# A change to a kernel

A Trainium2 kernel in raw Bass. Each change is traced through the code before it is run; then its result is given, and at the end why.

## The inputs

From the reference program:

~~~python
D_MODEL = 1024
BATCH = 1
SEQ = 256
DEPTH = 2
CHUNK = 64
N_MIXERS = 2
N_A_LAYERS = (DEPTH + 1) // 2
N_B_LAYERS = DEPTH // 2
EPS = 1e-6
RET_HEADS = 4
RET_QK_DIM = D_MODEL // RET_HEADS
RET_V_DIM = 2 * RET_QK_DIM
RET_V_WIDTH = RET_HEADS * RET_V_DIM
RET_IN_WIDTH = 2 * D_MODEL + 2 * RET_V_WIDTH
ROPE_BASE = 10000.0
SGU_BLOCK = 128
SGU_GROUPS = 8
SGU_FFN = 6 * D_MODEL
SGU_HALF = SGU_FFN // 2
SGU_GROUP_DIM = SGU_HALF // SGU_GROUPS
PEER_HEADS = 8
PEER_NKEYS = 128
PEER_EXPERTS = PEER_NKEYS * PEER_NKEYS
PEER_KEY_DIM = 256
PEER_HALF = PEER_KEY_DIM // 2
PEER_TOPK = 16
PEER_TOKEN_BLOCK = 128
DEPTH_2 = 1
MEM_LEN = 256
ATT_WIDTH = D_MODEL // 2
HEAD_DIM = 64
N_ATT_HEADS = ATT_WIDTH // HEAD_DIM
CONV_WIDTH = D_MODEL - ATT_WIDTH
CONV_K = 3
DILATED_PATTERNS = ((128, 1), (512, 4), (2048, 16))
N_MEM_HEADS = 4
MEM_HEAD_DIM = D_MODEL // N_MEM_HEADS
D_FF = 4 * D_MODEL
NORM_EPS = 1e-6
NEG_INF = -1e30
IN_COLS = 3 * ATT_WIDTH + 3 * CONV_WIDTH
def setup_inputs(seed=0):
    out = dict(first_inputs(seed))
    for name, value in second_inputs(seed + 1).items():
        if name != "x":
            out[name + "_2"] = value
    return out
def setup_inputs(seed=0):
    import zlib
    import numpy as np
    out = dict(_drawn_inputs(seed))
    spreads = {}
    factors = {'sgu_b_in': 4.619,
     'sgu_ln_g': 4.043,
     'sgu_ln_b': 7.774,
     'g_mix_2': 3.757,
     'g_attn_out_2': 8.0,
     'g_conv_out_2': 8.0,
     'g_xattn_2': 8.0,
     'g_mem_2': 8.0,
     'g_mlp_2': 4.993,
     'g_final_2': 2.736}
    for name, (base, spread) in spreads.items():
        noise = np.random.default_rng([zlib.crc32(name.encode()), seed]).standard_normal(out[name].shape)
        drawn = base * np.exp(spread * noise) if base else spread * noise
        out[name] = __import__('jax').numpy.asarray(drawn.astype(out[name].dtype))
    for name, factor in factors.items():
        out[name] = (out[name] * factor).astype(out[name].dtype)
    return out
~~~

## The kernel

This version passes the check below. Parts that the changes do not touch are left out, as marked.

~~~python
# ... lines 1 to 3 stand in the diff
from concourse import mybir
F32 = mybir.dt.float32
F32R = mybir.dt.float32r
BF16 = mybir.dt.bfloat16
I32 = mybir.dt.int32
U32 = mybir.dt.uint32
ALU = mybir.AluOpType
ACT = mybir.ActivationFunctionType
AX_X = mybir.AxisListType.X
P = 128
D = 1024
S = 256
TT = S // P
KD = D // P
# ... lines 18 to 25 left out
PEER_HEADS = 8
TOPK = 16
NKEYS = 128
EXPERTS = NKEYS * NKEYS
PICKS = PEER_HEADS * TOPK
# ... lines 31 to 37 left out
RH = 4
BN = 512
BK = 4
ROW_SLOTS = 10
DOTS = 16
DIAGS = 4
# ... lines 44 to 49 stand in the diff
PI_SAFE = 3.1415925
NORM = {0: 0, 1: 1, 2: 2, 3: 3, 6: 4, 4: 5, 5: 6, 7: 7, 8: 8, 9: 9}
def matrices(w):
    out = [(("ada", l), w["ada_w"][l], 8, range(12)) for l in range(2)]
    out += [(("ret_in",), w["ret_w_in"][0], 8, range(12)), (("ret_out",), w["ret_w_out"][0], 16, range(2)),
            (("query", 0), w["peer_w_query"][0], 8, range(4)),
            (("sgu_v",), w["sgu_w_in"][0], 8, range(6, 12)), (("sgu_u",), w["sgu_w_in"][0], 8, range(6)),
            (("sgu_out",), w["sgu_w_out"][0], 24, range(2)),
            (("query", 1), w["peer_w_query"][1], 8, range(4)),
# ... lines 59 to 61 left out
            (("down",), w["w_down_2"], 32, range(2))]
    return out
def k_order(mat, kt):
# ... lines 65 to 79 stand in the diff
def sums_in_order():
    out = [("ada", l, c) for l in range(2) for c in range(12)]
    out += [("ret_in", c) for c in range(12)] + [("ret_y", h) for h in range(RET_HEADS)] + [("ret_out", c) for c in range(2)]
    out += [("query", 0, c) for c in range(4)] + [("peer", 0, t) for t in range(TT)]
    out += [("sgu_v", c) for c in range(6)] + [("sgu_u", c) for c in range(6)] + [("sgu_out", c) for c in range(2)]
    out += [("query", 1, c) for c in range(4)] + [("peer", 1, t) for t in range(TT)]
# ... lines 86 to 91 left out
def small_in_order():
    def turned(n):
        return [("hT", n, t, g) for t in range(TT) for g in range(2)]
# ... lines 95 to 104 stand in the diff
    out += turned(5) + [("attT", 0)]
    for h in range(HEADS):
        out += [("atto", h)] + ([("attT", h + 1)] if h + 1 < HEADS else []) + ([("conv_sq",)] if h == CONV_AT else [])
# ... lines 108 to 112 left out
def two_blocks(nc, w, out):
    MATS = matrices(w)
    blocks, first_block_of = [], {}
    for name, ap, kt, ns in MATS:
        for n in ns:
            first_block_of[name + (n,)] = len(blocks)
            for kb in k_order(name, kt):
                blocks.append(ap[kb * BK * P:(kb + 1) * BK * P, n * BN:(n + 1) * BN].rearrange("(k p) n -> p k n", p=P))
# ... lines 121 to 123 left out
    for (name, _, kt, ns) in MATS:
        for n in ns:
            label = name + (n - 6 if name == ("sgu_v",) else n,)
            last = first_block_of[name + (n,)] + kt // BK - 1
            ends_sum[last] = ("kv", n + 1) if name == ("mem_kv",) else ("sum", SUM[label] + 1)
# ... lines 129 to 135 stand in the diff
        def sb(name, shape, dt=F32):
            return ctx.enter_context(nc.sbuf_tensor(name, shape, dt))
        def sem(name):
# ... lines 139 to 142 left out
        ring = sb("ring", [P, R, BK, BN])
# ... lines 144 to 146 left out
        ring_low = nc.alloc_sbuf_tensor_at("ring_low", [P, R, BK, BN], F32R, offset=ring_base)
        high_base = (nc.sbuf_base + 31) // 32 * 32
        ring_high = sb("ring_high", [P, RH, BK, BN], F32R)
# ... lines 150 to 166 left out
        hT_high, hT_low = at("hT_high", 0, KD, S, dt=F32R), at("hT_low", 2048, KD, S, dt=F32R)
        hT = (hT_high, hT_low)
        m_row, m_gain = at("m_row", 0, 2, 6, D), at("m_gain", 16384, 4, D)
        c_high, c_low, c_full = at("c_high", 12288, KD, P, dt=F32R), at("c_low", 13312, KD, P, dt=F32R), at("c_full", 14336, KD, P)
        r_qT, r_kT = at("r_qT", 4096, KD, S), at("r_kT", 6144, KD, S)
# ... lines 172 to 175 left out
        r_turn, r_int = at("r_turn", 23552, S), at("r_int", 23808, S, dt=I32)
        r_pos, r_ang = at("r_pos", 24064, S, dt=I32), at("r_ang", 24320, S)
        p_s, p_qT, p_keysT = at("p_s", 4096, TT, 2048), at("p_qT", 18432, 2, 4, S), at("p_keysT", 20480, 16, P)
# ... lines 179 to 185 stand in the diff
        p_posf = at("p_posf", 22848, 2, TOPK)
        p_cand, p_best, p_at = at("p_cand", 22880, TOPK, TOPK), at("p_best", 23136, TOPK), at("p_at", 23152, TOPK, dt=U32)
        p_ij, p_ijf, p_eq = at("p_ij", 23168, 2, TOPK, dt=U32), at("p_ijf", 23200, 2, TOPK), at("p_eq", 23232, 2, 256)
        p_i, p_ef, p_d, p_e = (at("p_i", 23744, 2, TOPK), at("p_ef", 23776, TOPK), at("p_d", 23792, TOPK),
                               at("p_e", 23808, TOPK))
        p_idx, p_gate = at("p_idx", 23824, PICKS, dt=I32), at("p_gate", 23952, PICKS)
        p_z, p_dot, p_act, p_w = at("p_z", 24080, 8), at("p_dot", 24088, DOTS), at("p_act", 24104, DOTS), at("p_w", 24120, DOTS)
        p_iota, p_diag = at("p_iota", 24136, TOPK), at("p_diag", 24160, DIAGS, P)
# ... lines 194 to 198 left out
        m_h = nc.alloc_sbuf_tensor_at("m_h", [P, TT, D], F32, offset=mod_base)[:]
        m_kT = nc.alloc_sbuf_tensor_at("m_kT", [P, KD, S], F32, offset=mod_base + 8192)[:]
        m_v = nc.alloc_sbuf_tensor_at("m_v", [P, TT, D], F32, offset=mod_base)[:]
        m_row_gain = nc.alloc_sbuf_tensor_at("m_row_gain", [P, D], F32, offset=mod_base + 8192)[:]
# ... lines 203 to 206 left out
        b_mT = (at("b_m_high", 12296, KD, S, dt=F32R), at("b_m_low", 14344, KD, S, dt=F32R))
# ... lines 208 to 210 left out
        n_qT, n_p, n_pT = at("n_qT", 6144, KD, S), at("n_p", 8192, 2, TT, S), at("n_pT", 9216, 2, TT, S)
        n_oT = (at("n_o_high", 10240, KD, S, dt=F32R), at("n_o_low", 12288, KD, S, dt=F32R))
# ... lines 213 to 240 left out
        uv_in = [sem(f"uv_in{i}") for i in range(ROW_SLOTS)]
# ... lines 242 to 254 left out
        def own(eng, step):
            count, pending = [0], {}
            def did(ins, signal=step, value=None):
                if signal is step:
# ... lines 259 to 262 left out
            def settle():
                for signal, value in pending.values():
                    eng.wait_ge(signal, value)
                pending.clear()
            return did, settle
        def wait_block_free(eng, old):
            if old in ends_sum:
                which, value = ends_sum[old]
                eng.wait_ge(kv_ready if which == "kv" else sum_ready, value)
            else:
                eng.wait_ge(w_used, old + 1 - sum(e <= old for e in ends_sum))
        def block_after(mat, n):
            return min(mat_ends[mat + (n,)][0] + 2, limit - 1)
# ... lines 276 to 287 left out
        loads = [0] * ROW_SLOTS
        for l in range(2):
            for s in range(TT * PICKS):
                loads[SLOT[l][s]] += 1
                landed[l, s] = (uv_in[SLOT[l][s]], 16 * loads[SLOT[l][s]])
# ... lines 293 to 295 left out
        def _(sp):
            with nc.allow_non_contiguous_dma(reason="one vector of 1024"):
                sp.dma_start(col[:, 0:KD], w["c"][0].rearrange("(k p) -> p k", p=P)).then_inc(c_in, 16)
            for i in range(limit):
# ... lines 300 to 312 left out
        def _(pool):
            def load_gain(n, row):
                if n >= 2:
                    pool.wait_ge(gain_used, n - 1)
                pool.dma_start(gain[:, n % 2, :], bc(row, [P, D])).then_inc(gain_in[n % 2], 16)
            def gathers(l):
# ... lines 319 to 332 stand in the diff
                G = nc.gpsimd
                did, settle = own(pool, pool_step)
                pool.wait_ge(conv_in_ready, 1)
# ... lines 336 to 349 left out
            experts = w["peer_uv"].rearrange("l e a d -> (l e) (a d)")
# ... lines 351 to 367 left out
            pool.wait_ge(dot_ready, 2 * TT * PICKS)
            rows = (w["norm_final"], w["g_mix_2"], w["g_xattn_2"], w["g_mlp_2"], w["g_final_2"])
            for n, row in enumerate(rows):
                if n == 4:
                    convolution()
                load_gain(n, row.rearrange("(a d) -> a d", a=1))
        @block.tensor
        def _(pe):
            def open_sum(name):
                i = SUM[name]
                if i >= 3:
                    pe.wait_ge(sum_taken[i % 3], i // 3)
# ... lines 380 to 383 left out
            def split(i):
                pe.wait_ge(w_low, i + 1)
                return ring_high[:, high_at[i]], ring_low[:, i % R]
            def tile_of(lhs, k, t):
                return lhs[:, t, k, :] if len(lhs.shape) == 4 else lhs[:, k, t * P:(t + 1) * P]
            def rows_product(name, mat, n, lhs, kt, before=None):
                open_sum(name)
                acc = sum_of(name)
                order = k_order(mat, kt)
                for step, kb in enumerate(order):
                    if before:
                        before(kb)
                    high, low = split(first_block_of[mat + (n,)] + step)
                    for t in range(TT):
                        for k in range(BK):
                            kk = kb * BK + k
                            a_high, a_low = tile_of(lhs[0], kk, t), tile_of(lhs[1], kk, t)
                            for j, (a, b) in enumerate(((a_high, high), (a_high, low), (a_low, high))):
                                mm = nc.tensor.matmul(acc[:, t, :], a, b[:, k, :],
# ... lines 403 to 412 stand in the diff
                    high, low = split(i)
                    for nt in range(4):
                        for k in range(BK):
                            kk = kb * BK + k
                            n_tile = slice(nt * P, (nt + 1) * P)
                            for j, (a, b) in enumerate(((high, rhs[0]), (high, rhs[1]), (low, rhs[0]))):
                                mm = nc.tensor.matmul(acc[:, nt // 2, nt % 2 * S:(nt % 2 + 1) * S], a[:, k, n_tile], b[:, kk, :],
                                                      start=(kk == 0 and nt % 2 == 0 and j == 0), stop=(kk == kt - 1 and j == 2),
                                                      skip_group_check=True)
                    mm.then_inc(sum_ready if kb == kt // BK - 1 else w_used, 1)
            def turn_rows(n, h):
                for t in range(TT):
                    pe.wait_ge(h_ready, TT * NORM[n] + t + 1)
                    for g in range(2):
                        name = ("hT", n, t, g)
                        open_small(name)
                        for k in range(4):
                            mm = nc.tensor.transpose(small_of(name)[:, k * P:(k + 1) * P],
                                                     h[:, t, (4 * g + k) * P:(4 * g + k + 1) * P], ident[:])
                        mm.then_inc(small_ready, 1)
            def parts_of_hT(n):
                def wait(kb):
                    for t in range(TT):
                        pe.wait_ge(*taken_small(("hT", n, t, kb)))
                return wait
            def wait_hT(n):
                for t in range(TT):
                    for g in range(2):
                        pe.wait_ge(*taken_small(("hT", n, t, g)))
            def retention():
                for c in range(4):
                    columns_product(("ret_in", c), ("ret_in",), c, hT, before=parts_of_hT(0))
                for c in range(4, 12):
                    rows_product(("ret_in", c), ("ret_in",), c, hT, KD)
# ... lines 447 to 459 left out
                for h in range(RET_HEADS):
# ... lines 461 to 463 left out
                    open_sum(name)
# ... lines 465 to 479 left out
                def next_head(kb):
                    if kb + 1 < RET_HEADS:
                        turn_head(kb + 1)
                    for b in (2 * kb, 2 * kb + 1):
# ... lines 484 to 487 left out
            def peer(l):
                n = 1 + 2 * l
                turn_rows(n, p_h)
                def scores(c):
                    pe.wait_ge(keys_in, 16 * (l + 1))
                    pe.wait_ge(*taken_sum(("query", l, c)))
                    for t in range(TT):
                        name = ("scores", l, c, t)
                        open_small(name)
                        for q in range(4):
                            mm = nc.tensor.matmul(small_of(name)[:, q * P:(q + 1) * P], p_qT[:, c % 2, q, t * P:(t + 1) * P],
                                                  p_keysT[:, 4 * c + q, :], start=True, stop=True)
                        mm.then_inc(small_ready, 1)
# ... lines 501 to 517 stand in the diff
                    acc = sum_of(name)
# ... lines 519 to 526 stand in the diff
                        mm.then_inc(uv_used, 1)
                    if h == PEER_HEADS - 1:
                        pe.wait_ge(uv_used, (l * TT + t + 1) * PICKS)
                        pe.sem_inc(sum_ready, 1)
            def memory_block(c, kb):
                if c == 0 and kb == 0:
                    wait_hT(6)
                    last = max(i for i in SUM.values() if i < SUM[("peer", 1, 0)] and i % 3 == kv_pair)
                    pe.wait_ge(sum_taken[kv_pair], last // 3 + 1)
                if c and kb == 0:
                    pe.wait_ge(kv_taken, c)
                acc = pair[kv_pair]
                high, low = split(first_block_of[("mem_kv", c)] + kb)
                for k in range(BK):
                    kk = kb * BK + k
                    if c < 2:
                        for nt in range(4):
                            n_tile = slice(nt * P, (nt + 1) * P)
                            for j, (a, b) in enumerate(((high, hT[0]), (high, hT[1]), (low, hT[0]))):
                                mm = nc.tensor.matmul(acc[:, nt // 2, nt % 2 * S:(nt % 2 + 1) * S], a[:, k, n_tile], b[:, kk, :],
                                                      start=(kk == 0 and nt % 2 == 0 and j == 0), stop=(kk == KD - 1 and j == 2),
                                                      skip_group_check=True)
                    else:
                        for t in range(TT):
                            a_high, a_low = tile_of(hT[0], kk, t), tile_of(hT[1], kk, t)
                            for j, (a, b) in enumerate(((a_high, high), (a_high, low), (a_low, high))):
                                mm = nc.tensor.matmul(acc[:, t, :], a, b[:, k, :], start=(kk == 0 and j == 0),
                                                      stop=(kk == KD - 1 and j == 2))
                mm.then_inc(kv_ready if kb == 1 else w_used, 1)
            def sgu():
                turn_rows(2, s_h)
                for c in range(6):
                    rows_product(("sgu_v", c), ("sgu_v",), 6 + c, hT, KD, parts_of_hT(2))
# ... lines 560 to 574 left out
                for c in range(6):
                    columns_product(("sgu_u", c), ("sgu_u",), c, hT)
# ... lines 577 to 587 left out
                def mix_next(kb):
                    for b in (2 * kb + 2, 2 * kb + 3):
                        if b < CU // 2:
                            mix(b)
                    pe.wait_ge(us_done, 2 * kb + 2)
# ... lines 593 to 596 left out
            def softmax_turned(tag, h, blocks_of):
                name = (tag + "T", h)
                open_small(name)
                for q, src in enumerate(blocks_of):
                    mm = nc.tensor.transpose(small_of(name)[:, q * P:(q + 1) * P], src, ident[:])
                mm.then_inc(small_ready, 1)
            def hybrid():
                pe.wait_ge(kv_taken, 4)
                turn_rows(5, b_h)
                def att_scores(h):
                    name = ("att", h)
                    open_sum(name)
# ... lines 609 to 627 left out
                columns_product(("w_in", 0), ("w_in",), 0, hT, before=parts_of_hT(5))
                columns_product(("w_in", 1), ("w_in",), 1, hT)
                rows_product(("w_in", 2), ("w_in",), 2, hT, KD)
# ... lines 631 to 633 left out
                columns_product(("w_in", 4), ("w_in",), 4, hT)
                att_scores(1)
                att_turn(0)
                columns_product(("w_in", 5), ("w_in",), 5, hT)
                pe.wait_ge(*taken_sum(("w_in", 2)))
                for h in range(HEADS):
# ... lines 640 to 644 left out
                    if h == 0:
                        columns_product(("w_in", 3), ("w_in",), 3, hT)
# ... lines 647 to 652 left out
                def halves(kb):
                    if kb == 1:
# ... lines 655 to 665 left out
                rows_product(("w_out", 0), ("w_out",), 0, b_mT, KD, halves)
                rows_product(("w_out", 1), ("w_out",), 1, b_mT, KD)
            def memory():
                turn_rows(7, b_h)
                def scores(h):
                    name = ("matt", h)
                    open_sum(name)
                    acc = sum_of(name)
                    for t in range(TT):
                        for e in range(2):
                            mm = nc.tensor.matmul(acc[:, t, 0:S], n_qT[:, 2 * h + e, t * P:(t + 1) * P],
                                                  m_kT[:, 2 * h + e, :], start=(e == 0), stop=(e == 1))
                    mm.then_inc(sum_ready, 1)
# ... lines 679 to 691 left out
                def later_heads(kb):
                    if kb == 0:
# ... lines 694 to 700 left out
                columns_product(("q_mem", 0), ("q_mem",), 0, hT, before=parts_of_hT(7))
# ... lines 702 to 716 left out
            def mlp():
# ... lines 718 to 720 left out
                for c in range(2):
                    rows_product(("down", c), ("down",), c, f_a, 32, lambda kb: pe.wait_ge(a_low, kb + 1))
            pe.wait_ge(c_ready, 2)
            for l in range(2):
                for c in range(12):
# ... lines 726 to 730 left out
                    for kb in range(2):
# ... lines 732 to 738 left out
                        mm.then_inc(sum_ready if kb == 1 else w_used, 1)
# ... lines 740 to 748 left out
        def _(dve):
# ... lines 750 to 753 left out
            def lows(upto):
                while split_blocks[0] <= upto:
                    i = split_blocks[0]
                    dve.wait_ge(w_high, i + 1)
                    did(V.tensor_tensor(ring_low[:, i % R], ring[:, i % R], ring_high[:, high_at[i]].bitcast(F32), ALU.subtract),
                        w_low, i + 1)
                    split_blocks[0] += 1
# ... lines 761 to 765 left out
            def lows_hT(n):
                for t in range(TT):
                    for g in range(2):
                        name = ("hT", n, t, g)
                        part = (slice(None), slice(4 * g, 4 * g + 4), slice(t * P, (t + 1) * P))
                        low_of(hT_low[part], hT_high[part], small_of(name)[:, :].rearrange("p (k t) -> p k t", t=P), name)
            def norm(n, src, dst, scale, shift=None, gain_row=None, tmp=None):
                i = NORM[n]
                tmp = dst if tmp is None else tmp
                settle()
                if n == 6:
                    dve.wait_ge(mem_in, 16)
                    dve.wait_ge(mem_gain_in, 16)
                dve.sem_inc(x_ready, 1)
                if gain_row is not None:
                    dve.wait_ge(gain_in[gain_row % 2], 16 * (gain_row // 2 + 1))
                if n != 6:
                    for t in range(TT):
                        did(V.tensor_tensor(tmp[:, t, :], src[:, t, :], scale, ALU.mult))
                    settle()
                if gain_row is not None:
                    dve.sem_inc(gain_used, 1)
                dve.wait_ge(root_ready, i + 1)
                did(V.reciprocal(rstd[:], root[:]))
                settle()
                for t in range(TT):
                    if n == 6:
                        ins = V.scalar_tensor_tensor(out=dst[:, t, :], in0=src[:, t, :], scalar=rstd[:, t:t + 1], in1=scale,
                                                     op0=ALU.mult, op1=ALU.mult)
                    elif shift is None:
                        ins = V.tensor_scalar(dst[:, t, :], tmp[:, t, :], rstd[:, t:t + 1], None, ALU.mult)
                    else:
                        ins = V.scalar_tensor_tensor(out=dst[:, t, :], in0=tmp[:, t, :], scalar=rstd[:, t:t + 1], in1=shift,
                                                     op0=ALU.mult, op1=ALU.add)
                    did(ins, h_ready, TT * i + t + 1)
            def add_product(name, c, tmp, gate=None):
# ... lines 802 to 804 left out
                if gate is None:
# ... lines 806 to 814 left out
            def modulations():
# ... lines 816 to 818 left out
                for l in range(2):
                    flat = m_row[0:1, l].rearrange("p a d -> p (a d)")
                    for c in range(12):
                        name = ("ada", l, c)
                        lows(block_after(("ada", l), c))
# ... lines 824 to 826 left out
                        if l == 1 and c == 7:
                            dve.wait_ge(x_in, 16)
                            dve.wait_ge(mod_in[0], 16)
                            norm(0, x, r_h, mod[:, 0, 1, :], mod[:, 0, 0, :])
                            lows(block_after(("ada", l), 8))
                            lows_hT(0)
                    settle()
                    dve.wait_ge(m_gain_in, 64)
                    for j, part in enumerate((1, 4)):
                        did(V.scalar_tensor_tensor(out=m_row[0:1, l, part, :], in0=m_row[0:1, l, part, :], scalar=1.0,
# ... lines 837 to 839 left out
            def rotary_tables():
# ... lines 841 to 849 left out
                for part in (TWO_PI_1, TWO_PI_2, TWO_PI_3):
                    did(V.scalar_tensor_tensor(out=r_ang, in0=r_turn, scalar=-part, in1=r_ang, op0=ALU.mult, op1=ALU.add))
# ... lines 852 to 877 left out
            def retention():
                for c in range(12):
                    lows(block_after(("ret_in",), c))
# ... lines 881 to 916 left out
                for c in range(2):
                    lows(block_after(("ret_out",), c))
                    add_product(("ret_out", c), c, r_tmp[:, :, :], mod[:, 0, 2, :])
                sublayer_done()
            def choose(l, i, step):
                t, h = divmod(i, PEER_HEADS)
                unit = l * UNITS + i
                sq = [P, TOPK, TOPK]
                cand = p_cand.rearrange("p a b -> p (a b)")
                rows = [p_s[:, t, h * 256 + p * P:h * 256 + (p + 1) * P] for p in range(2)]
                eqs = [p_eq[:, p, :].rearrange("p (a b) -> p a b", b=TOPK) for p in range(2)]
                chose_before()
                if step == 0:
                    dve.wait_ge(*taken_small(("scores", l, h // 2, t)))
# ... lines 931 to 972 left out
                elif step == 15:
                    chose(V.tensor_reduce(p_i.rearrange("p a b -> p (a b)"), p_eq.rearrange("p a (b c) -> p (a b) c", c=TOPK), AX_X, ALU.add))
                    chose(V.tensor_scalar(p_gate[:, h * TOPK:(h + 1) * TOPK], p_e, p_z[:, 1:2], None, ALU.mult))
                    chose_before()
                    chose(V.tensor_scalar(p_ef, p_i[:, 0, :], float(NKEYS), float(l * EXPERTS), ALU.mult, ALU.add))
                    chose_before()
                    chose(V.tensor_tensor(p_idx[:, h * TOPK:(h + 1) * TOPK], p_ef, p_i[:, 1, :], ALU.add), idx_ready, unit + 1)
# ... lines 980 to 986 stand in the diff
                n = 1 + 2 * l
# ... lines 988 to 1005 stand in the diff
                        late = LEAD + 2
                        if i == 0 and k < STEPS // 2:
                            choose(l, 1, 2 * k)
                            choose(l, 1, 2 * k + 1)
                        if 0 < i < UNITS - 1 and k < late:
# ... lines 1011 to 1020 stand in the diff
                sublayer_done()
            def add_experts(l, t):
# ... lines 1023 to 1033 left out
            def sgu():
                did(V.memset(s_wsT[CHUNK:P, :, 0:CHUNK], 0.0), ws_zero, 1)
                dve.wait_ge(mod_in[0], 32)
                norm(2, x, s_h, mod[:, 0, 1, :], mod[:, 0, 0, :])
                lows_hT(2)
                dve.wait_ge(sgu_in, 16 * 6)
                for c in range(6):
                    name = ("sgu_v", c)
                    lows(block_after(("sgu_v",), 6 + c))
# ... lines 1043 to 1048 left out
                lows(block_after(("sgu_u",), 0))
# ... lines 1050 to 1053 left out
                lows(block_after(("sgu_u",), 1))
# ... lines 1055 to 1059 left out
                lows(block_after(("sgu_u",), 2))
# ... lines 1061 to 1064 left out
                lows(block_after(("sgu_u",), 3))
                did(V.tensor_scalar(ms[:], hs[:, 4:6], 1.0 / HALF, EPS, ALU.mult, ALU.add), v_ms, 1)
                lows(block_after(("sgu_u",), 4))
# ... lines 1068 to 1072 left out
                lows(block_after(("sgu_u",), 5))
                for b in range(CU // 2):
# ... lines 1075 to 1096 left out
                    if b >= 2 and b % 2 == 0:
                        lows(first_block_of[("sgu_out", 0)] + b // 2 + 1)
                us_low(CU // 2 - 1)
                for c in range(2):
                    lows(block_after(("sgu_out",), c))
                    add_product(("sgu_out", c), c, s_vbias[:, 0:1024].rearrange("p (a b) -> p a b", b=512), mod[:, 0, 2, :])
                sublayer_done()
            def hybrid():
                norm(4, x, x, gain[:, 0, :], gain_row=0, tmp=b_h)
                norm(5, x, b_h, gain[:, 1, :], gain_row=1)
                lows_hT(5)
                def att_max(h):
                    name = ("att", h)
                    dve.wait_ge(sum_ready, SUM[name] + 1)
                    for t, (a, b) in enumerate(((0, P), (P, 384))):
# ... lines 1112 to 1114 left out
                    for t, (a, b) in enumerate(((0, P), (P, 384))):
# ... lines 1116 to 1118 left out
                def att_sum(h):
                    dve.wait_ge(e_ready, 2 * (h + 1))
                    for t, (a, b) in enumerate(((0, P), (P, 384))):
# ... lines 1122 to 1139 left out
                for c in range(3):
                    lows(block_after(("w_in",), c))
# ... lines 1142 to 1145 left out
                lows(block_after(("w_in",), 4))
                att_max(1)
                lows(block_after(("w_in",), 5))
# ... lines 1149 to 1156 left out
                lows(block_after(("w_in",), 3))
# ... lines 1158 to 1194 left out
                for c in range(2):
                    lows(block_after(("w_out",), c))
                    add_product(("w_out", c), c, None)
            def memory():
                norm(7, x, b_h, gain[:, 0, :], gain_row=2)
                lows_hT(7)
                lows(block_after(("q_mem",), 0))
# ... lines 1202 to 1217 left out
                for h in range(0, MEM_HEADS, 2):
# ... lines 1219 to 1223 left out
                    if h == 0:
                        lows(block_after(("q_mem",), 1))
# ... lines 1226 to 1232 left out
                for c in range(2):
                    lows(block_after(("o_mem",), c))
                    add_product(("o_mem", c), c, None)
            def mlp():
                norm(8, x, b_h, gain[:, 1, :], gain_row=3)
                lows_hT(8)
                for c in range(8):
                    lows(block_after(("up",), c))
# ... lines 1241 to 1245 left out
                for c in range(2):
                    lows(block_after(("down",), c))
                    add_product(("down", c), c, None)
                norm(9, x, b_h, gain[:, 0, :], gain_row=4)
# ... lines 1250 to 1262 left out
        def _(act):
# ... lines 1264 to 1266 left out
            def highs(upto):
                while split_blocks[0] <= upto:
                    i = split_blocks[0]
                    if high_before[i] is not None:
                        wait_block_free(act, high_before[i])
                    act.wait_ge(w_in[i % R], 16 * (i // R + 1))
                    did(A.activation(ring_high[:, high_at[i]], ring[:, i % R], ACT.Copy), w_high, i + 1)
                    split_blocks[0] += 1
# ... lines 1275 to 1285 left out
            def take_hT(n):
                for t in range(TT):
                    for g in range(2):
                        name = ("hT", n, t, g)
                        act.wait_ge(small_ready, SMALL[name] + 1)
                        high_of(hT_high[:, 4 * g:4 * g + 4, t * P:(t + 1) * P],
                                small_of(name)[:, :].rearrange("p (k t) -> p k t", t=P))
# ... lines 1293 to 1300 left out
            def retention():
                load_keys(0)
                for c in range(4):
                    highs(block_after(("ret_in",), c))
# ... lines 1305 to 1309 left out
                for c in range(4):
                    highs(block_after(("ret_in",), 4 + c))
                    take_sum(("ret_in", 4 + c), r_v[:, :, c * 512:(c + 1) * 512])
                for c in range(4):
                    highs(block_after(("ret_in",), 8 + c))
# ... lines 1315 to 1334 left out
                for c in range(2):
                    highs(block_after(("ret_out",), c))
            def load_keys(l):
                act.dma_start(p_keysT, w["keys_turned"][l]).then_inc(keys_in, 16)
            def peer(l):
                n = 1 + 2 * l
                act.wait_ge(x_ready, NORM[n] + 1)
                if l == 0:
                    act.dma_start(p_iota, bc(w["iota"], [P, TOPK])).then_inc(iota_in, 16)
                if l == 1:
                    act.dma_start(m_row_gain, bc(w["g_mem_2"].rearrange("(a d) -> a d", a=1), [P, D])).then_inc(mem_gain_in, 16)
                    act.dma_start(m_h, w["mem_2"][0].rearrange("(t p) d -> p t d", p=P)).then_inc(mem_in, 16)
                norm_root(n, x)
                take_hT(n)
                def exponentials(i):
                    act.wait_ge(best_ready, l * UNITS + i + 1)
                    did(A.activation(p_e, p_d, ACT.Exp), exp_ready, l * UNITS + i + 1)
                def take_query(c):
                    take_sum(("query", l, c), columns(p_qT[:, c % 2]))
                def take_scores(c):
# ... lines 1355 to 1384 stand in the diff
                        act.wait_ge(dot_ready, n + 1)
                        d = n % DOTS
                        did(A.activation(p_act[:, d:d + 1], p_dot[:, d:d + 1], ACT.Gelu_apprx_tanh))
                        settle()
                        did(A.activation(p_w[:, d:d + 1], p_act[:, d:d + 1], ACT.Copy, scale=p_gate[:, s % PICKS:s % PICKS + 1]))
                        settle()
                        if n >= DIAGS:
                            act.wait_ge(uv_used, n - DIAGS + 1)
# ... lines 1393 to 1400 stand in the diff
                act.dma_start(s_ws, w["sgu_w_s"][0].rearrange("g i j -> i g j")).then_inc(sgu_in, 16)
                act.dma_start(s_vbias, bc(w["sgu_b_in"][0:1, HALF:2 * HALF], [P, HALF])).then_inc(sgu_in, 16)
                act.dma_start(s_bs.rearrange("p g i -> p (g i)"), bc(w["sgu_b_s"].rearrange("a g i -> a (g i)"), [P, GROUPS * P])).then_inc(sgu_in, 16)
# ... lines 1404 to 1408 left out
                take_hT(2)
                for c in range(6):
                    highs(block_after(("sgu_v",), 6 + c))
# ... lines 1412 to 1423 left out
                for c in range(6):
                    name = ("sgu_u", c)
                    highs(block_after(("sgu_u",), c))
# ... lines 1427 to 1435 left out
                for b in range(CU // 2):
                    act.wait_ge(us_ready, b + 1)
                    high_of(s_us[0][:, 2 * b:2 * b + 2, :], s_t[:, 4 + 2 * (b % 2):6 + 2 * (b % 2), :])
                    if b >= 2 and b % 2 == 0:
                        highs(first_block_of[("sgu_out", 0)] + b // 2 + 1)
                load_keys(1)
                for c in range(2):
                    highs(block_after(("sgu_out",), c))
            def hybrid():
# ... lines 1445 to 1453 left out
                take_hT(5)
                def exponentials(h):
                    act.wait_ge(smax_ready, h + 1)
                    for t, (a, b) in enumerate(((0, P), (P, 384))):
                        sm = b_sm[:, h % 2, a:b]
                        did(A.activation(sm, sm, ACT.Exp, bias=hp[h % 2][:, 2 + t:3 + t], scale=HD ** -0.5), e_ready, 2 * h + t + 1)
# ... lines 1460 to 1462 left out
                for step, (c, dst) in enumerate(chunks):
                    highs(block_after(("w_in",), c))
                    if dst is not None:
# ... lines 1466 to 1468 left out
                    if step >= 2:
                        exponentials(step - 2)
                for h in range(2, HEADS - 1):
                    take_turned(h + 1)
                    if h + 2 < HEADS:
                        exponentials(h + 2)
# ... lines 1475 to 1484 left out
                for c in range(2):
                    highs(block_after(("w_out",), c))
            def memory():
                norm_root(7, x)
                take_hT(7)
                def queries(c):
                    take_sum(("q_mem", c), columns(n_qT[:, 4 * c:4 * c + 4, :]))
                def exponentials(h):
                    act.wait_ge(smax_ready, HEADS + h + 1)
                    if h >= 2:
                        act.wait_ge(*taken_small(("mattT", h - 2)))
                    for t in range(TT):
                        did(A.activation(n_p[:, h % 2, t, :], sum_of(("matt", h))[:, t, 0:S], ACT.Exp, bias=hp[h % 2][:, 2 + t:3 + t],
                                         scale=256 ** -0.5, accum_out=hp[h % 2][:, 4 + t:5 + t]), e_ready, 2 * (HEADS + h) + t + 1)
                def turned_and_out(h):
                    for g in (h, h + 1):
                        take_small(("mattT", g), n_pT[:, g % 2, :, :].rearrange("p m t -> p (m t)"), small_of(("mattT", g))[:, :])
                    for g in (h, h + 1):
                        act.wait_ge(small_ready, SMALL[("matto", g)] + 1)
                        high_of(n_oT[0][:, 2 * g:2 * g + 2, :].rearrange("p e t -> p (e t)"), small_of(("matto", g))[:, :])
                        if h == 0:
                            exponentials(g + 2)
                highs(block_after(("q_mem",), 0))
                queries(0)
                exponentials(0)
                exponentials(1)
                highs(block_after(("q_mem",), 1))
# ... lines 1512 to 1514 left out
                for c in range(2):
                    highs(block_after(("o_mem",), c))
            def mlp():
                norm_root(8, x)
                take_hT(8)
                for c in range(8):
                    name = ("up", c)
                    highs(block_after(("up",), c))
# ... lines 1523 to 1530 left out
                for c in range(2):
                    highs(block_after(("down",), c))
# ... lines 1533 to 1537 left out
            for k in range(KD):
# ... lines 1539 to 1541 left out
            for l in range(2):
                for c in range(12):
                    highs(block_after(("ada", l), c))
                    if l == 1 and c == 7:
                        norm_root(0, x)
                        highs(block_after(("ada", l), 8))
                        take_hT(0)
# ... lines 1549 to 1555 left out
def shape_constants():
# ... lines 1557 to 1572 left out
    return {"ident": np.eye(P, dtype=f), "decay": decay, "att_mask": fold(mask), "att_many": fold(many),
            "inv_freq": inv_freq.reshape(P, 1), "iota": np.arange(TOPK, dtype=f).reshape(1, TOPK)}
# ... lines 1575 to 1594 left out
~~~

## The check

Each version is built for the chip and then run in the instruction-level simulator with its race detector on. The run must end, and the outputs must be finite and agree with the reference within bounds. A version can fail by a data race, a semaphore race, a deadlock, NaN or inf, wrong values, a read of memory that it has not written, or a refusal by the build. The simulator fills memory that was never written with NaN and refuses most reads of bytes that still belong to an earlier tile.

## Change 1, to the kernel above

~~~diff
--- before.py
+++ after.py
@@ -1,3 +1,4 @@
+import collections
 from contextlib import ExitStack
 import numpy as np
 import concourse.bass as bass
@@ -44,6 +45,9 @@
 STEPS = 16
 LEAD = 7
 CONV_AT = 4
+OPEN_AT = 40
+OPEN_LOW_AT = 200
+KV_UNIT = 3
 TWO_PI_1 = 6.28125
 TWO_PI_2 = 0.0019350051879882812
 TWO_PI_3 = float(2 * np.pi - 6.28125 - 0.0019350051879882812)
@@ -65,15 +69,19 @@
     order = list(range(kt // BK))
     return order[::-1] if mat == ("w_out",) else order
 def pick_slots():
-    at = [[s % ROW_SLOTS for s in range(TT * PICKS)],
-          [s % 8 for s in range(TT * PICKS // 2 + 32)] + [s % ROW_SLOTS for s in range(TT * PICKS // 2 - 32)]]
-    before, held = [], {}
+    opened = [{0: (0, 1, 2, 3, 4, 6, 7), OPEN_AT: (5, 8, 9)}, {0: (0, 1, 2, 3, 4, 6, 7), OPEN_AT: (5,), OPEN_LOW_AT: (8, 9)}]
+    at, before, held = [], [], {}
     for l in range(2):
-        row = []
-        for s, slot in enumerate(at[l]):
-            row.append(held.get(slot))
+        free, row, old = collections.deque(), [], []
+        for s in range(TT * PICKS):
+            free.extendleft(reversed(opened[l].get(s, ())))
+            slot = free.popleft()
+            free.append(slot)
+            row.append(slot)
+            old.append(held.get(slot))
             held[slot] = l * TT * PICKS + s
-        before.append(row)
+        at.append(row)
+        before.append(old)
     return at, before
 def numbered(names):
     return {name: i for i, name in enumerate(names)}
@@ -95,10 +103,9 @@
     out = turned(0) + [("ret_s", h) for h in range(RET_HEADS)] + [("ygT", b) for b in range(8)]
     for l in range(2):
         out += turned(1 + 2 * l)
-        out += [("scores", l, c, t) for c in range(3) for t in range(TT)]
+        out += [("scores", l, c, t) for c in range(4) for t in range(TT)]
         if l == 1:
             out += turned(6)
-        out += [("scores", l, 3, t) for t in range(TT)]
         if l == 0:
             out += turned(2) + [("wsT", b) for b in range(2)] + [("ws_sum", b) for b in range(2)]
             out += [("mixed", b) for b in range(CU // 2)]
@@ -129,7 +136,9 @@
             mat_ends[name + (n,)] = [first_block_of[name + (n,)] + kt // BK - 1]
     limit = len(blocks)
     kv_first = first_block_of[("mem_kv", 0)]
-    high_at = [i % 2 if kv_first <= i < kv_first + 8 else i % RH for i in range(limit)]
+    query_first = [first_block_of[("query", l, 0)] for l in range(2)]
+    paired = {i for l in range(2) for i in range(query_first[l], query_first[l] + 10)} | set(range(kv_first, kv_first + 10))
+    high_at = [i % 2 if i in paired else i % RH for i in range(limit)]
     high_before = [max((j for j in range(i) if high_at[j] == high_at[i]), default=None) for i in range(limit)]
     SLOT, SLOT_BEFORE = pick_slots()
     with ExitStack() as ctx:
@@ -179,7 +188,7 @@
         arena_rows = [at(f"uv{i}", 8192 + 2048 * i, 2, D) for i in range(6)]
         low_rows = [at(f"uv_low{i}", 2048 * i, 2, D) for i in range(2)]
         high_rows = [nc.alloc_sbuf_tensor_at(f"uv_high{i}", [P, 2, D], F32, offset=high_base + 8192 * (2 + i))[:] for i in range(2)]
-        uv_rows = [arena_rows + low_rows + high_rows, arena_rows + high_rows + low_rows]
+        uv_rows = arena_rows + high_rows + low_rows
         p_h = nc.alloc_sbuf_tensor_at("p_h", [P, TT, D], F32, offset=gain_base)[:]
         p_tmp = at("p_tmp", 4096, D)
         p_row, p_top, p_pos = at("p_row", 22528, 2, NKEYS), at("p_top", 22784, 2, TOPK), at("p_pos", 22816, 2, TOPK, dt=U32)
@@ -319,14 +328,14 @@
                 for s in range(TT * PICKS):
                     if s % TOPK == 0:
                         pool.wait_ge(idx_ready, l * UNITS + s // TOPK + 1)
-                    if s == 5:
+                    if s == OPEN_AT:
                         pool.wait_ge(small_ready, SMALL[("scores", l, 3, TT - 1)] + 1)
-                    if l == 1 and SLOT[l][s] >= 8:
+                    if l == 1 and s == OPEN_LOW_AT:
                         pool.wait_ge(kv_ready, 4)
                     if SLOT_BEFORE[l][s] is not None:
                         pool.wait_ge(uv_used, SLOT_BEFORE[l][s] + 1)
                     k = s % PICKS
-                    nc.gpsimd.indirect_dma_start(uv_rows[l][SLOT[l][s]].rearrange("p a d -> p (a d)"), None, experts,
+                    nc.gpsimd.indirect_dma_start(uv_rows[SLOT[l][s]].rearrange("p a d -> p (a d)"), None, experts,
                                                  bass.IndirectOffsetOnAxis(ap=p_idx[:, k:k + 1], axis=0))\
                         .then_inc(landed[l, s][0], 16)
             def convolution():
@@ -403,10 +412,12 @@
                                                       start=(step == 0 and k == 0 and j == 0),
                                                       stop=(step == len(order) - 1 and k == BK - 1 and j == 2))
                     mm.then_inc(sum_ready if step == len(order) - 1 else w_used, 1)
-            def columns_product(name, mat, n, rhs, kt=KD, before=None):
-                open_sum(name)
+            def columns_product(name, mat, n, rhs, kt=KD, before=None, parts=None):
+                parts = range(kt // BK) if parts is None else parts
+                if 0 in parts:
+                    open_sum(name)
                 acc = sum_of(name)
-                for kb in range(kt // BK):
+                for kb in parts:
                     if before:
                         before(kb)
                     i = first_block_of[mat + (n,)] + kb
@@ -501,17 +512,21 @@
                 columns_product(("query", l, 0), ("query", l), 0, hT, before=parts_of_hT(n))
                 scores(0)
                 columns_product(("query", l, 1), ("query", l), 1, hT)
-                columns_product(("query", l, 2), ("query", l), 2, hT)
                 scores(1)
-                columns_product(("query", l, 3), ("query", l), 3, hT)
-                scores(2)
-                if l == 1:
-                    turn_rows(6, m_h)
-                scores(3)
+                def between(s):
+                    if s in (2, 10, 18, 26):
+                        part = (2, 10, 18, 26).index(s)
+                        c = 2 + part // 2
+                        columns_product(("query", l, c), ("query", l), c, hT, parts=(part % 2,))
+                    if s in (16, 32):
+                        scores(1 + s // 16)
+                    if l == 1 and s == 36:
+                        turn_rows(6, m_h)
+                    j = s // TOPK - KV_UNIT
+                    if l == 1 and s % TOPK == 0 and 0 <= j < 8:
+                        memory_block(j // 2, j % 2)
                 for i in range(UNITS):
                     t, h = divmod(i, PEER_HEADS)
-                    if l == 1 and i < 8:
-                        memory_block(i // 2, i % 2)
                     name = ("peer", l, t)
                     if h == 0:
                         open_sum(name)
@@ -519,8 +534,9 @@
                     for k in range(h * TOPK, (h + 1) * TOPK):
                         s = t * PICKS + k
                         n = l * TT * PICKS + s
+                        between(s)
                         pe.wait_ge(diag_ready, n + 1)
-                        v = uv_rows[l][SLOT[l][s]][:, 1, :]
+                        v = uv_rows[SLOT[l][s]][:, 1, :]
                         for half in range(2):
                             mm = nc.tensor.matmul(acc[:, half, :], p_diag[:, n % DIAGS, :], v[:, half * 512:(half + 1) * 512],
                                                   start=(k == 0), stop=(k == PICKS - 1))
@@ -980,7 +996,7 @@
             def dot(l, s):
                 dve.wait_ge(*landed[l, s])
                 n = l * TT * PICKS + s
-                u = uv_rows[l][SLOT[l][s]][:, 0, :]
+                u = uv_rows[SLOT[l][s]][:, 0, :]
                 V.tensor_tensor_reduce(out=u, in0=u, in1=p_h[:, s // PICKS, :], scale=1.0, scalar=0.0, op0=ALU.mult, op1=ALU.add,
                                        accum_out=p_dot[:, n % DOTS:n % DOTS + 1]).then_inc(dot_ready, 1)
             def peer(l):
@@ -988,18 +1004,16 @@
                 dve.wait_ge(mod_in[1], 16 * (l + 1))
                 norm(n, x, p_h, mod[:, 1, 1, :], mod[:, 1, 0, :])
                 lows_hT(n)
-                lows(block_after(("query", l), 0))
+                first = query_first[l]
+                lows(first + 2)
+                if l == 1:
+                    norm(6, m_h, m_h, m_row_gain)
+                lows(first + 3)
                 dve.wait_ge(iota_in, 16)
                 for step in range(STEPS):
                     choose(l, 0, step)
-                for c in range(1, 3):
-                    lows(block_after(("query", l), c))
-                settle()
-                if l == 1:
-                    norm(6, m_h, m_h, m_row_gain)
-                    lows_hT(6)
-                    lows(kv_first + 1)
-                    settle()
+                lows(first + 4)
+                settle()
                 for i in range(UNITS):
                     for k in range(TOPK):
                         dot(l, i * TOPK + k)
@@ -1011,10 +1025,15 @@
                             choose(l, i + 1, k + LEAD)
                         if i + 2 < UNITS and k >= late:
                             choose(l, i + 2, k - late)
-                        if k == late and l == 1 and i < 8:
-                            lows(min(kv_first + i + 2, limit - 1))
-                        if k == late and l == 0 and i == 1:
-                            lows(block_after(("query", l), 3))
+                        s = i * TOPK + k
+                        if s in (3, 9, 17):
+                            lows(first + 5 + (3, 9, 17).index(s))
+                        if s == 40:
+                            if l == 1:
+                                lows_hT(6)
+                            lows(first + 9)
+                        if k == late and l == 1 and KV_UNIT <= i < KV_UNIT + 8:
+                            lows(kv_first + i - KV_UNIT + 2)
                     if i == PEER_HEADS:
                         add_experts(l, 0)
                 add_experts(l, 1)
@@ -1355,30 +1374,26 @@
                     for t in range(TT):
                         name = ("scores", l, c, t)
                         take_small(name, p_s[:, t, c * 512:(c + 1) * 512], small_of(name)[:, :])
-                highs(block_after(("query", l), 0))
-                take_query(0)
-                take_scores(0)
-                highs(block_after(("query", l), 1))
-                take_query(1)
-                exponentials(0)
-                highs(block_after(("query", l), 2))
-                take_query(2)
-                take_scores(1)
-                take_query(3)
-                take_scores(2)
+                first = query_first[l]
+                highs(first + 2)
                 if l == 1:
                     norm_root(6, m_h)
-                    take_hT(6)
-                    highs(kv_first + 1)
-                take_scores(3)
+                take_query(0)
+                highs(first + 3)
+                take_scores(0)
+                highs(first + 4)
+                exponentials(0)
+                take_query(1)
+                take_scores(1)
+                highs(first + 5)
                 for i in range(UNITS):
-                    if l == 1 and i in (2, 4, 6, 8):
-                        c = i // 2 - 1
+                    if l == 1 and i in (5, 7, 9, 11):
+                        c = (i - KV_UNIT) // 2 - 1
                         act.wait_ge(kv_ready, c + 1)
                         dst = columns(m_kT[:, 4 * c:4 * c + 4, :]) if c < 2 else m_v[:, :, (c - 2) * 512:(c - 1) * 512]
                         did(A.activation(dst, pair[kv_pair][:, :, :], ACT.Copy), kv_taken, c + 1)
-                    if l == 1 and i < 8:
-                        highs(min(kv_first + i + 2, limit - 1))
+                    if l == 1 and KV_UNIT <= i < KV_UNIT + 8:
+                        highs(kv_first + i - KV_UNIT + 2)
                     for k in range(TOPK):
                         s = i * TOPK + k
                         n = l * TT * PICKS + s
@@ -1393,8 +1408,16 @@
                         did(A.activation(p_diag[:, n % DIAGS, :], ident[:], ACT.Copy, scale=p_w[:, d:d + 1]), diag_ready, n + 1)
                         if k == (6 if i == 0 else 4) and i + 1 < UNITS:
                             exponentials(i + 1)
-                        if l == 0 and i == 1 and k == 8:
-                            highs(block_after(("query", l), 3))
+                        if s in (6, 14):
+                            highs(first + 6 + s // 14)
+                        if s in (13, 29):
+                            take_query(2 + s // 29)
+                        if s in (18, 34):
+                            take_scores(2 + s // 34)
+                        if s == 38:
+                            if l == 1:
+                                take_hT(6)
+                            highs(first + 9)
                 act.wait_ge(uv_used, TT * PICKS * (l + 1))
             def sgu():
                 act.wait_ge(x_ready, NORM[2] + 1)
~~~

### Trace

1. The hunks in order.
- `import collections`; constants `OPEN_AT = 40`, `OPEN_LOW_AT = 200`, `KV_UNIT = 3`.
- `pick_slots` becomes a queue of opened slots and fills `SLOT` and `SLOT_BEFORE`.
- Small PSUM names: scores c=3 now precede `turned(6)`.
- `high_at`: ten blocks from each query start and ten from `kv_first` use slots 0/1.
- `uv_rows` is one list: arena 0-5, high 6-7, low 8-9.
- Pool waits move to s=40 and s=200.
- `columns_product` gets `parts`.
- PE: `between(s)` places queries 2-3, scores 2-3, turn 6 and the memory blocks inside the gather loop.
- DVE and ACT move their splits, `norm(6)` and takes to match.

2. Slots. Layer 0 cycles 0,1,2,3,4,6,7 for s=0..39. At s=40, `extendleft(reversed(...))` puts 5,8,9 in front, so s=40,41,42 take 5,8,9. Layer 1 takes 5 at s=40, and 8,9 at s=200,201. `old` holds the global number of the last user, and Pool waits `uv_used` for it plus one. s=39 waits for s=32. `loads` and `landed` are computed from the same `SLOT`, so they follow.

3. Do rows overlap live data? Rows 0-4 cover 8192..18431; `p_s` ends at 8191 and `p_qT` starts at 18432. Row 5 is exactly `p_qT`, and rows 8,9 are `hT_high` and `hT_low`. In layer 0 these open after `small_ready` for scores (3, t=1). PE matmuls complete in program order, so query 3's reads of hT and the scores' reads of `p_qT` are over. In layer 1, hT is read until memory block (3,1); Pool waits `kv_ready` 4 before s=200. Both close.

4. High rows 6,7 are now open from s=5. Block counts: 48 ada, 24 ret_in, 8 ret_out give `query_first[0]`=80; 8+12+12+12 more give 124. Both are multiples of 4. Slots 2,3 last held 78,79 (122,123), whose products precede the norm that leads to `idx_ready`. Blocks 80..89 use 0,1, and 90 and 91 return to 2,3. ACT asks for 90 only in `sgu`, after `act.wait_ge(uv_used, TT * PICKS * (l + 1))`. In layer 1 the last block in the loop is `kv_first`+9. The `mem_kv` place in `matrices` is left out; the kernel's order of use puts it at 132, so 124..141 are paired and 142 waits for `hybrid`. No overlap.

5. PSUM sums. Let query 0 be index a: queries a..a+3, peers a+4 and a+5. PE opens peer 0 before query 2. Is that a bank clash? Modulo 3 they are a+1 and a+2; query 3 takes bank a. `open_sum` for peer 0 needs query 1 taken, which ACT does before its loop. Peer 1 needs query 2 taken, at ACT s=13. `sum_ready` counts completions: query 2 at s=10, query 3 at s=26, peer 0 at s=127, still in index order. Accumulations that interleave lie in different pairs, so no `first_mm` clears another's bits, the hazard the Trainium skill's page "PSUM — Partial Sum Buffer" describes. `memory_block` waits for the last user of `kv_pair`; the choice of that pair is left out but its `SUM` is unchanged.

6. Prologue by hand. ACT highs 82 waits for block 80's product; DVE has already made low 80 and 81 in `block_after` of the preceding matrix. DVE then lows 82, and for l=1 increments `x_ready`; ACT's `norm_root(6)` follows highs(first+2), so `root_ready` comes. ACT takes query 0, highs 83, takes scores 0, highs 84 (waits block 82, whose low exists). DVE lows 83, then chooses unit 0, needing scores 0 and `exponentials(0)`, both reachable without low 84. Then DVE lows 84. No cycle.

7. Loop part one. PE between(2) uses block 84, low ready. DVE s=3 lows 85, high made before the loop. ACT s=6 highs 86, waiting block 84: PE did it ahead of matmul 2, and ACT at s=6 needed only `uv_used` 3. `exponentials(1)` at s=6 needs unit 1's best; DVE issues steps 0..15 in k=0..7 before its wait at s=9. The exact step of `best_ready` is left out, but the k=6 placement is unchanged. DVE s=9 lows 86. PE s=10 uses 85. ACT s=13 takes query 2; s=14 highs 87 after query 2's sum. PE s=16 scores 2; ACT takes them at s=18, needing `uv_used` 15. DVE s=17 lows 87. PE s=18 and s=26 use 86, 87; ACT takes query 3 at 29; PE s=32 scores 3; ACT s=34 takes them.

8. Who reads the new scores? `choose` unit 4 starts at DVE s=41 and needs c=2, taken at 18. Unit 6 starts at s=73, needs c=3, taken at 34. The `p_qT[:, c % 2]` rewrites follow scores 0 and 1 in PE order. Both are satisfied.

9. Turn 6 at PE s=36. Is this a cycle? PE may stop until ACT and DVE take the first small tiles. ACT reaches 38 with `uv_used` 35, and needs 35 for s=38: n-DIAGS+1 = 35. PE has finished s=0..35, so 36. DVE must reach s=40: gathers 36..39 need s=29..32 used, and gather 40 has fresh slot 5 and needs only scores 3. `choose(l,3,15)` at DVE s=40 needs ACT's `exponentials(3)`, issued at s=36. So DVE reaches `lows_hT(6)` and PE resumes. The small names agree with this order.

10. Memory blocks. ACT i=3 highs 134 waits block 132, done by PE at s=48 ahead of diag 48; its low was made at DVE s=40. DVE i=3,k=9 lows 134, PE s=80 uses it. Block 139 is lowered at i=8, used at s=160. ACT i=5 waits `kv_ready` 1, given at s=64; PE s=80 waits `kv_taken` 1, given at i=5 start. i=11 takes c=3 with `kv_ready` 4 from s=160. Last high, 141 at i=10, waits for 139, done at s=160. `w_used` is incremented in block order. The chain runs.

11. Aliases: `m_kT` overwrites `m_row_gain` at i=5, after norm 6; `m_v` overwrites `m_h` at i=9, after turn 6. `norm(6)` is now earlier, while hT of norm 3 is still being read. It writes `m_h`, `rstd`, and `norm_root`'s own scratch, whose lines are left out; printed lines show no overlap. `root` is rewritten only after `x_ready`, which follows DVE's settled reciprocal.

12. Names: `between` binds its own `c`, `part`, `j`; PE's and ACT's reuse of `n` comes after its last use for the norm. `parts=(1,)` skips `open_sum` and signals `sum_ready`; start flags remain at kk=0. No new operand kind appears.

13. Nothing printed fails. The riskiest access is the gather over hT and `p_qT` at s=40..42, closed by `pool.wait_ge(small_ready, SMALL[("scores", l, 3, TT - 1)] + 1)`. The tightest progress point, turn 6, also resolves. The residual doubt is the unseen scratch of `norm_root` and DVE/ACT lines. The forecast is a pass.

Verdict before the run: it passes the check (chance of passing: 80 in 100).

### Result

The version passed the check. It also gave the right result on a Trainium2 chip.

## Why change 1 passed

A near version deadlocked:

~~~text
DeadlockException: Deadlock detected!
simulate(): machine quiescent with 8 timeline(s) still parked — deadlock:
  Core 0: ACT waits for DVE, DVE waits for ACT.
  Core 0: ACT is stuck at I-18032 (Activation, kernel.py:1302): x_ready (Sem126) is 4 and must be >= 5. DVE I-13276 (EventSemaphore, just before kernel.py:805) would add 1, but comes 3 instructions after I-13269, where DVE is stuck; 5 more instructions would add to it.
  Core 0: DVE is stuck at I-13269 (TensorTensor, kernel.py:774): w_high (Sem104) is 126 and must be >= 127. ACT I-18041 (Activation, kernel.py:1292) would add 1, but comes 5 instructions after I-18032, where ACT is stuck; 69 more instructions would add to it.
[cut]
~~~

From that version to this one:

~~~diff
--- before.py
+++ after.py
@@ -1376,7 +1376,7 @@
                         take_small(name, p_s[:, t, c * 512:(c + 1) * 512], small_of(name)[:, :])
                 first = query_first[l]
+                highs(first + 2)
                 if l == 1:
                     norm_root(6, m_h)
-                highs(first + 2)
                 take_query(0)
                 highs(first + 3)
~~~

The fragile place is the start of layer 1's `peer`, where ACT and DVE each wait for the other in turn. DVE runs `lows(first + 2)` before `norm(6, m_h, m_h, m_row_gain)`. Here `first` is 124, so block 126 needs `w_high` of at least 127, which only ACT's `highs(first + 2)` gives. `norm` then does `dve.sem_inc(x_ready, 1)`. ACT's `norm_root(6, m_h)` needs that increment: with `NORM[6]` equal to 4, `x_ready` must reach 5.

In this version `highs(first + 2)` stands before `norm_root(6, m_h)`. Its own wait is for block 124, the earlier user of the same high slot. The PE can finish that block without norm 6, because DVE and ACT have already supplied hT and the parts of 124. So ACT produces 126, DVE lowers it and raises `x_ready`, and `norm_root` proceeds.

The near version has the two ACT statements the other way round. Its message shows ACT stuck with `x_ready` at 4 of 5 and DVE stuck with `w_high` at 126 of 127, each needed increment lying behind the other engine's wait. The rule comes from the code and the message: each engine's stream is in order, so an increment placed after a wait cannot help to meet it.

This version also gave the right result on a Trainium2 chip. The near version on a chip: not run.

The trace in hindsight. Step 6 decided it: "ACT's `norm_root(6)` follows highs(first+2), so root_ready comes". The near message confirms its block numbers, since 124 + 2 = 126 and the wait is for 127. Step 13 nevertheless named the gathers and turn 6 as the tightest places and passed over this order.

Step 9 is false where it says gather 40 "has fresh slot 5 and needs only scores 3". Turn 6 is in layer 1, and `held` survives from layer 0, so that gather also waits `uv_used` for slot 5's last layer 0 user; ACT's wait at the end of layer 0 had already covered it.

Steps 4, 5, 7 and 11 leaned on left-out lines: the place of `mem_kv`, the choice of `kv_pair`, the step of `best_ready`, and `norm_root`'s scratch. The pass shows no failure from these.

To carry over. When work moves between two in-order engines that signal each other, list both streams side by side and check that no wait for the other engine's signal stands ahead of the increment the other engine needs in order to reach that same signal, here `highs(first + 2)` before `norm_root(6, m_h)`.
